# A change to a kernel

A Trainium2 kernel in Tile. Each change is traced through the code before it is run; then its result is given, and at the end why.

## The inputs

From the reference program:

~~~python
D_MODEL = 2048
BATCH = 1
SEQ = 512
DEPTH = 2
N_MIXERS = 2
N_RET_LAYERS = (DEPTH + 1) // 2
N_MLA_LAYERS = DEPTH // 2
EPS = 1e-6
ROPE_BASE = 10000.0
BLOCK = 128
RET_HEADS = 8
RET_DK = D_MODEL // RET_HEADS
RET_DV = 2 * RET_DK
RET_WIDTH = RET_HEADS * RET_DV
RET_QK = RET_HEADS * RET_DK
RET_IN = 2 * RET_QK + 2 * RET_WIDTH
MLA_HEADS = 16
MLA_NOPE = 128
MLA_ROPE = 64
MLA_V = 128
MLA_Q_RANK = 512
MLA_KV_RANK = 512
MLA_WIDTH = MLA_HEADS * MLA_V
MLA_IN = MLA_Q_RANK + MLA_KV_RANK + MLA_ROPE + MLA_WIDTH
kernel_name = "hybrid_retention_mla_adaln"
_drawn_inputs = setup_inputs
def setup_inputs(seed: int = 0) -> dict:
    key = jax.random.key(seed)
    ks = jax.random.split(key, 18)
    def w(k, shape, fan_in, gain=1.0):
        return jax.random.normal(k, shape, jnp.float32) * (gain * fan_in ** -0.5)
    def gain(k, shape):
        return 1.0 + 0.05 * jax.random.normal(k, shape, jnp.float32)
    x = jax.random.normal(ks[0], (BATCH, SEQ, D_MODEL), jnp.float32)
    c = jax.random.normal(ks[1], (BATCH, D_MODEL), jnp.float32)
    start = jax.random.randint(ks[2], (BATCH, 1), 0, 1024, dtype=jnp.int32)
    positions = start + jnp.arange(SEQ, dtype=jnp.int32)[None, :]
    return {
        "x": x,
        "c": c,
        "positions": positions,
        "ada_w": w(ks[3], (DEPTH, D_MODEL, 3 * D_MODEL), D_MODEL, 0.5),
        "ada_b": 0.01 * jax.random.normal(ks[4], (DEPTH, 3 * D_MODEL), jnp.float32),
        "norm_g": gain(ks[5], (DEPTH, D_MODEL)),
        "ret_w_in": w(ks[6], (N_RET_LAYERS, D_MODEL, RET_IN), D_MODEL),
        "ret_gn_g": gain(ks[7], (N_RET_LAYERS, RET_WIDTH)),
        "ret_w_out": w(ks[8], (N_RET_LAYERS, RET_WIDTH, D_MODEL), RET_WIDTH),
        "mla_w_in": w(ks[9], (N_MLA_LAYERS, D_MODEL, MLA_IN), D_MODEL),
        "mla_q_norm_g": gain(ks[10], (N_MLA_LAYERS, MLA_Q_RANK)),
        "mla_w_uq": w(ks[11], (N_MLA_LAYERS, MLA_Q_RANK, MLA_HEADS * (MLA_NOPE + MLA_ROPE)), MLA_Q_RANK),
        "mla_kv_norm_g": gain(ks[12], (N_MLA_LAYERS, MLA_KV_RANK)),
        "mla_w_ukv": w(ks[13], (N_MLA_LAYERS, MLA_KV_RANK, MLA_HEADS * (MLA_NOPE + MLA_V)), MLA_KV_RANK),
        "mla_w_out": w(ks[14], (N_MLA_LAYERS, MLA_WIDTH, D_MODEL), MLA_WIDTH),
        "final_norm_g": gain(ks[15], (D_MODEL,)),
    }
def setup_inputs(seed=0):
    import zlib
    import numpy as np
    out = dict(_drawn_inputs(seed))
    spreads = {}
    factors = {'ada_b': 5.757,
     'norm_g': 2.897,
     'ret_gn_g': 5.685,
     'mla_q_norm_g': 8.0,
     'mla_kv_norm_g': 8.0}
    for name, (base, spread) in spreads.items():
        noise = np.random.default_rng([zlib.crc32(name.encode()), seed]).standard_normal(out[name].shape)
        drawn = base * np.exp(spread * noise) if base else spread * noise
        out[name] = jnp.asarray(drawn.astype(out[name].dtype))
    for name, factor in factors.items():
        out[name] = (out[name] * factor).astype(out[name].dtype)
    return out
~~~

## The kernel

This version passes the check below. Parts that the changes do not touch are left out, as marked.

~~~python
import math
from contextlib import ExitStack, contextmanager
import concourse.bass as bass
import concourse.tile as tile
from concourse import mybir
from concourse.masks import make_causal_mask, make_identity
from concourse._compat import with_exitstack
F32 = mybir.dt.float32
F32R = mybir.dt.float32r
I32 = mybir.dt.int32
AF = mybir.ActivationFunctionType
ALU = mybir.AluOpType
AX = mybir.AxisListType
P = 128
T = 512
NT = T // P
D = 2048
KD = D // P
EPS = 1e-6
RH = 8
# ... lines 21 to 62 left out
):
    nc = tc.nc
    PE, ACT, DVE, POOL = nc.tensor, nc.scalar, nc.vector, nc.gpsimd
    x = x[0]
    w_ret_in, w_ret_out = ret_w_in[0], ret_w_out[0]
    w_mla_in, w_uq, w_ukv, w_mla_out = mla_w_in[0], mla_w_uq[0], mla_w_ukv[0], mla_w_out[0]
    base = ctx.enter_context(tc.tile_pool(name="base", bufs=1))
    psum = ctx.enter_context(tc.tile_pool(name="psum", bufs=4, space=bass.MemoryType.PSUM))
    dram = ctx.enter_context(tc.tile_pool(name="dram", bufs=1, space=bass.MemoryType.DRAM))
    qk_d = dram.tile([RH * T, T], F32, name="qk_d")
# ... lines 73 to 78 left out
    def big(name, dt=F32R):
        return base.tile([P, 2, T], dt, tag="big", bufs=16, name=name)
    def k4(name, dt=F32R):
        return base.tile([P, 2, T], dt, tag="k4", bufs=8, name=name)
    def k4b(name, dt=F32R):
        return base.tile([P, 2, T], dt, tag="k4b", bufs=4, name=name)
    def tmp(name, shape=(P, T)):
        return base.tile(list(shape), F32, tag="tmp", bufs=6, name=name)
    def acc(name):
        return psum.tile([P, T], F32, tag="acc", bufs=4, name=name)
    def aux(name):
        return psum.tile([P, T], F32, tag="aux", bufs=4, name=name)
    def small(name, n=1):
        return base.tile([P, n], F32, tag="small", bufs=24, name=name)
# ... lines 93 to 105 left out
        DVE.tensor_scalar(out=v, in0=src, scalar1=mul, scalar2=EPS, op0=ALU.mult, op1=ALU.add)
        r = small(f"{name}_r", n)
        POOL.tensor_tensor(out=r, in0=v, in1=mhalf[:, :n], op=ALU.pow)
# ... lines 109 to 112 left out
    def load_w(parts, a, b, name, later=None, where=None):
        raw = base.tile([P, a, b], F32, tag="raw", bufs=3, name=f"{name}_raw")
        for dst, src in parts:
            nc.sync.dma_start(dst(raw), src)
        where = where or (("whi", 3), ("wlo", 3))
        hi, lo = (
            base.tile([P, a, b], F32R, tag=tag, bufs=n, name=f"{name}_{p}") for p, (tag, n) in zip(("hi", "lo"), where)
# ... lines 120 to 125 left out
    def rows(w, u, n, c0, cn):
        return w[u * n * P : (u + 1) * n * P, c0 : c0 + cn].rearrange("(k p) n -> p k n", p=P)
    def whole(raw):
        return raw
    def mm3(o, lhs, rhs, first, last, seeded=False):
        PE.matmul(o, lhs[0], rhs[0], start=first and not seeded, stop=False, skip_group_check=seeded)
        PE.matmul(o, lhs[0], rhs[1], start=False, stop=False, skip_group_check=seeded)
        return PE.matmul(o, lhs[1], rhs[0], start=False, stop=last, skip_group_check=seeded)
    def chunk(units, banks, lhs, rhs, evac, tail=1, order=None, seeded=False):
        nu, nb = len(units), len(banks)
# ... lines 136 to 138 left out
        for ui, (load, kts) in enumerate(units[: nu - tail]):
            w = load()
            steps = [(ki, b) for ki in range(len(kts)) for b in order]
            if ui == 0:
                steps = [(ki, b) for b in order for ki in range(len(kts))]
# ... lines 144 to 178 left out
    a_col = [base.tile([P, KD], F32, name=f"a_col{i}") for i in range(2)]
    b_col = [base.tile([P, KD], F32, name=f"b_col{i}") for i in range(2)]
# ... lines 181 to 195 left out
        ACT.activation(hf, src, AF.Identity, bias=bi, scale=sc)
# ... lines 197 to 199 left out
    def rotary_tables(cos, sin, col, signed, name, queue, place=None):
# ... lines 201 to 205 left out
        DVE.tensor_scalar(out=r, in0=r, scalar1=rt[:, col : col + 1], scalar2=None, op0=ALU.mult)
        magic = 1.5 * 2.0**23
        DVE.tensor_scalar(out=k, in0=r, scalar1=1.0 / (2 * math.pi), scalar2=magic, op0=ALU.mult, op1=ALU.add)
        DVE.tensor_scalar(out=k, in0=k, scalar1=-magic, scalar2=None, op0=ALU.add)
        yield
        DVE.tensor_scalar(out=kh, in0=k, scalar1=magic * 2048, scalar2=None, op0=ALU.add)
        DVE.tensor_scalar(out=kh, in0=kh, scalar1=-magic * 2048, scalar2=None, op0=ALU.add)
        DVE.tensor_sub(k, k, kh)
        yield
        rest, step = 2 * math.pi, 2.0**-9
# ... lines 216 to 223 left out
        DVE.tensor_scalar(out=r, in0=r, scalar1=lim, scalar2=-lim, op0=ALU.min, op1=ALU.max)
        DVE.scalar_tensor_tensor(out=k, in0=r, scalar=-1.0, in1=r, op0=ALU.mult, op1=ALU.max)
        yield
        ACT.activation(sin, r, AF.Sin)
        ACT.activation(cos, k, AF.Sin, bias=rt[:, 3:4], scale=-1.0)
# ... lines 229 to 246 left out
    hT = [None] * KD
    crow = ones[:, 0:1]
    NU = KD // 2
# ... lines 250 to 257 left out
    def first_load(kind, u):
        cn = 512
        tags = (("k4b", 4), ("k4b", 4)) if kind == "g" else (("whi", 3), ("wlo", 3))
        raw = base.tile([P, 2, cn], F32, tag="raw", bufs=3, name=f"{kind}0_{u}_raw")
        c0 = {"v": 4096, "g": 8192}.get(kind)
        for dst, src in qk_parts(0, u) if kind == "qk" else [(whole, rows(w_ret_in, u, 2, c0, cn))]:
            nc.sync.dma_start(dst(raw), src)
        def prepare():
            hl = [base.tile([P, 2, cn], F32R, tag=t, bufs=n, name=f"{kind}0_{u}_{t}{i}") for i, (t, n) in enumerate(tags)]
            ACT.copy(hl[0], raw)
            loaded[kind, u] = hl
            return lambda: DVE.tensor_sub(hl[1], raw, hl[0].bitcast(F32))
# ... lines 270 to 296 left out
    def make_first(kt):
        k1 = slice(kt, kt + 1)
        ACT.activation(b_col[0][:, k1], mods[kt, 0], AF.Identity, bias=bias_c[0][:, k1])
        ACT.activation(a_col[0][:, k1], mods[kt, 1], AF.Identity, bias=bias1[:, k1], scale=norm_c[0][:, k1])
        hT[kt] = big(f"hT_{kt}")
        return make_h(0, kt, xT[kt // 2][:, kt % 2, :], hT[kt])
    def swap(old, new):
        old_banks, back = banks.get(old, [None] * 4), partial.pop(new, [None] * 4)
        partial[old], banks[new] = [], []
        for b in range(4):
            if old is not None:
                keep = l0p.tile([P, T], F32, tag="part", bufs=5, name=f"part_{old}_{len(loaded)}_{b}")
# ... lines 309 to 326 left out
    def product(kind, kt, b, n):
        lhs, rhs = first_sets[kind][1](loaded[kind, kt // 2], kt, b)
        i, j = ((0, 0), (0, 1), (1, 0))[n] if kind == "v" else ((0, 0), (1, 0), (0, 1))[n]
        PE.matmul(
            banks[kind][b], lhs[i], rhs[j], start=kt + n == 0, stop=kt == KD - 1 and n == 2, skip_group_check=True,
        )
# ... lines 333 to 349 left out
    xT = [k4(f"x_{u}", F32) for u in range(NU)]
# ... lines 351 to 356 left out
    def load_mods(kt, which=range(2)):
# ... lines 358 to 386 left out
    def add_squares(u, first, last):
        for t in range(NT):
            PE.matmul(
                x_sums[:, t : t + 1], sq[u][:, 0, t * P : (t + 1) * P], crow, start=first and t == 0, stop=last,
                skip_group_check=True,
# ... lines 392 to 423 left out
        POOL.tensor_tensor(out=r, in0=v, in1=mhalf, op=ALU.pow)
# ... lines 425 to 451 left out
    low = queued(make_first, 0)
# ... lines 453 to 456 left out
    def load_unit(u):
        here, there = ("qk", "v") if u % 2 == 0 else ("v", "qk")
# ... lines 459 to 464 left out
    def prepare(u):
        here, there = ("qk", "v") if u % 2 == 0 else ("v", "qk")
        if u > 1:
            queued(normalise, u)
        for s in range(2):
            queued(sum_mod, 2 * u, s)
        queued(sum_mod, 2 * u + 1, 0)
        low_here = queued(prepares[here, u])
        queued(low_here)
        low = queued(make_first, 2 * u)
        queued(sum_mod, 2 * u + 1, 1)
        queued(low)
        low_g, low_there = (queued(prepares[kind, u]) for kind in ("g", there))
        low = queued(make_first, 2 * u + 1)
        for fn in (low_g, low_there, low):
            queued(fn)
# ... lines 481 to 483 left out
    banks["g"] = [aux(f"g0_{b}") for b in range(4)]
# ... lines 485 to 487 left out
    low = queued(prepares["qk", 0])
    queued(low)
    queued(swap, "v", "qk")
    queued(sum_mod, 1, 1)
    low = queued(make_first, 1)
    queued(products, "qk", 0)
    queued(normalise, 1)
    queued(low)
    queued(products, "qk", 1)
    queued(products, "g", 1)
    queued(swap, "qk", "v")
    prepare(1)
    queued(products, "v", 1)
    for u in range(1, NU):
        here, there = ("qk", "v") if u % 2 == 0 else ("v", "qk")
        more = u + 1 < NU
        if more:
            load_unit(u + 1)
        for kt in (2 * u, 2 * u + 1):
            queued(products, here, kt)
        for kt in (2 * u, 2 * u + 1):
            queued(products, "g", kt)
        if more:
            queued(swap, here, there)
            prepare(u + 1)
        else:
            queued(hand_over)
        if u == NU - 2:
            for _ in range(8):
                queued(next, tables)
        queued(bank_products, there, u)
    qk0, g0 = banks["qk"], banks["g"]
    def keep_rows(ps, dst_d, r0, name, func=AF.Identity, own=None):
        st = lpp.tile([P, T], F32, tag="st", bufs=2, name=name) if own is None else own(name)
        ACT.activation(st, ps, func)
        POOL.dma_start(dst_d[r0 : r0 + P, :], st)
    H = T // 2
    def sums_tile(n, more):
        shape = [P, 2, 2, H]
        if n < 8:
            return base.tile(shape, F32R, tag="k4", bufs=8, name=f"sums_{n}")
# ... lines 529 to 545 stand in the diff
            kt, half = n
            o = half * H + b * P
# ... lines 548 to 559 stand in the diff
        def step(u):
            w = {}
            def load():
                w["raw"] = base.tile([P, kn, cn], F32, tag="raw", bufs=3, name=f"{name}_{u}_r")
                for dst, src in parts(u):
                    nc.sync.dma_start(dst(w["raw"]), src)
            def prepare():
                w["hl"] = [
                    base.tile([P, kn, cn], F32R, tag=tag, bufs=3, name=f"{name}_{u}_{tag[1]}") for tag in ("whi", "wlo")
                ]
                split(w["raw"], *w["hl"])
            def multiply():
                if u == 0:
                    for b in range(n):
                        banks[b] = take(f"{name}_{b}")
                order = [(ki, b) for ki in range(kn) for b in range(n)]
                if u in (0, nu - 1):
                    order = [(ki, b) for b in range(n) for ki in range(kn)]
                for ki, b in order:
                    last = u == nu - 1 and ki == kn - 1
                    kt = u * kn + ki
                    mm3(banks[b], lhs(w["hl"], ki, kt, b), rhs(w["hl"], ki, kt, b), kt == 0, last, seeded)
            def follow():
                if u == nu - 1:
                    for b in range(n):
                        evac(b, banks[b])
            res = Step(load, prepare, multiply, follow, **{k: v(u) for k, v in kw.items()})
            res.w, res.banks = w, banks
            return res
        return [step(u) for u in range(nu)]
    def halves(t, n):
        return tuple((t[0][:, j, :], t[1][:, j, :]) for j in range(n))
    def turns(raw_tags, part_tags):
        n = [0, 0]
        def raw_tile(shape, name):
            n[0] += 1
            pool, tag, bufs = raw_tags[n[0] % len(raw_tags)]
            return pool().tile(shape, F32, tag=tag, bufs=bufs, name=f"{name}_r")
        def part_tiles(shape, name):
            n[1] += 1
            pool, tags, bufs = part_tags[n[1] % len(part_tags)]
            return [pool().tile(shape, F32R, tag=tag, bufs=bufs, name=f"{name}_{p}") for p, tag in zip("hl", tags)]
        return raw_tile, part_tiles
    def seven_steps(h, block, form, raw_tile, part_tiles, finish, rows):
        x_, s_, y_, z_, m1, m4, m5 = ([None] * 2 for _ in range(7))
        def product(banks, n, u, w, first):
            for b in range(2):
                a = form(n, u, b)
                PE.matmul(banks[b], a[0], w[0], start=first, stop=False, skip_group_check=True)
                PE.matmul(banks[b], a[0], w[1], start=False, stop=False, skip_group_check=True)
                PE.matmul(banks[b], a[1], w[0], start=False, stop=True, skip_group_check=True)
        def put_by(ps, name):
            m = tmp(name)
            ACT.copy(m, ps)
            return m
        def step(second, u):
            n = f"vg{h}_{int(second)}{u}"
            w = {}
            def load():
                e_shape = [P, T] if second else [P, 2, T]
                if second:
                    w["o"], w["e"] = raw_tile([P, 2, T], f"{n}o"), raw_tile(e_shape, f"{n}e")
                    nc.sync.dma_start(w["o"], block(2 * u + 1, slice(0, 2)))
                    nc.sync.dma_start(w["e"], block(2 * u, 1))
                else:
                    w["e"], w["o"] = raw_tile(e_shape, f"{n}e"), raw_tile([P, 2, T], f"{n}o")
                    nc.sync.dma_start(w["e"], block(2 * u, slice(0, 2)))
                    nc.sync.dma_start(w["o"], block(2 * u + 1, slice(0, 2)))
            def prepare():
                e, o = w["e"], w["o"]
                if not second:
                    eh, el = part_tiles([P, 2, T], f"{n}e")
                    DVE.tensor_sub(e[:, 1, :], e[:, 1, :], e[:, 0, :])
                    ACT.copy(eh, e)
                    DVE.tensor_sub(o[:, 1, :], o[:, 1, :], e[:, 1, :])
                    DVE.tensor_sub(o[:, 0, :], o[:, 0, :], o[:, 1, :])
                    DVE.tensor_sub(el, e, eh.bitcast(F32))
                    oh, ol = part_tiles([P, 2, T], f"{n}o")
                    ACT.copy(oh, o)
                    DVE.tensor_sub(ol, o, oh.bitcast(F32))
                    w["b11"], w["t1"] = halves((eh, el), 2)
                    w["t4"], w["t2"] = halves((oh, ol), 2)
                else:
                    oh, ol = part_tiles([P, 2, T], f"{n}o")
                    ACT.copy(oh, o)
                    DVE.tensor_sub(e, o[:, 1, :], e)
                    DVE.tensor_sub(ol, o, oh.bitcast(F32))
                    eh, el = part_tiles([P, T], f"{n}e")
                    ACT.copy(eh, e)
                    DVE.tensor_sub(el, e, eh.bitcast(F32))
                    w["b21"], w["b22"] = halves((oh, ol), 2)
                    w["t3"] = (eh, el)
            def multiply():
                if not second:
                    if u == 0:
                        for f, l, t in ((acc, x_, "x"), (acc, s_, "s"), (aux, z_, "z"), (aux, y_, "y")):
                            l[:] = [f(f"{t}{h}_{b}") for b in range(2)]
                    forms = [(x_, (0, 0), "b11"), (s_, 1, "t1"), (z_, (1, 1), "t4"), (y_, 2, "t2")]
                    if u == KD // 2 - 1:
                        forms = [forms[i] for i in (0, 3, 1, 2)]
                else:
                    forms = [(x_, (1, 0), "b21"), (y_, 3, "t3"), (s_, 4, "b22")]
                    if u == KD // 2 - 1:
                        forms = [forms[i] for i in (0, 2, 1)]
                for banks, f, k in forms:
                    product(banks, f, u, w[k], not second and u == 0)
            def follow():
                if not second and u == KD // 2 - 1:
                    m1[:] = [put_by(x_[b], f"m1_{h}_{b}") for b in range(2)]
                    for b in range(2):
                        DVE.tensor_add(y_[b], y_[b], m1[b])
                    m5[:] = [put_by(s_[b], f"m5_{h}_{b}") for b in range(2)]
                    for b in range(2):
                        DVE.tensor_add(s_[b], y_[b], m5[b])
                if second and u == 0:
                    m4[:] = [put_by(z_[b], f"m4_{h}_{b}") for b in range(2)]
                if second and u == KD // 2 - 1:
# ... lines 677 to 682 stand in the diff
            for b in range(2):
                keep_rows(x_[b], v_d, h * T + b * P, f"v{h}_st{b}")
            for b in range(2):
                keep_rows(s_[b], g_d, h * T + b * P, f"g{h}_st{b}", AF.Silu, tmp)
            for b in range(2):
                r0 = h * T + (2 + b) * P
                DVE.tensor_add(m4[b], m4[b], y_[b])
                POOL.dma_start(v_d[r0 : r0 + P, :], m4[b])
                DVE.tensor_add(m5[b], m5[b], y_[b])
                ACT.activation(m5[b], m5[b], AF.Silu)
                POOL.dma_start(g_d[r0 : r0 + P, :], m5[b])
# ... lines 694 to 700 stand in the diff
        ((lambda: lpp, "own_r", 3), (lambda: base, "raw", 3)),
        ((lambda: lpp, ("own_h", "own_l"), 1), *3 * ((lambda: base, ("whi", "wlo"), 3),)),
    )
    def staged1(name):
        f = lpp.tile([P, 4, H], F32, tag="own_r", bufs=3, name=name)
        return f[:, 0:2, :], f[:, 2:4, :]
    def more1(shape, name):
        return lpp.tile(shape, F32R, tag="sums", bufs=4, name=name)
    def qk_parts_of(h):
        return lambda u: qk_parts(h, u)
    def in_turn(i):
        return None if i % 2 else tmp
    def qk_steps(h, **kw):
        return plain_steps(
            8, 2, qk_parts_of(h), 512, f"qk{h}", acc, 4,
# ... lines 716 to 726 stand in the diff
        for i, sect, part in pieces:
            name = f"mod_{i}_{sect}_{part}"
            mc = base.tile([P, 2, 8], F32, tag="mod_c", bufs=2, name=f"{name}_c")
            for b in range(8):
                for j in range(2):
                    tag, bufs = buffers[n % len(buffers)]
                    n += 1
                    aw = pool.tile([P, 2, T], F32, tag=tag, bufs=bufs, name=f"{name}_{b}{j}")
                    r0 = sect * D + (8 * part + b) * P
                    nc.sync.dma_start(
                        aw, ada_t[i, r0 : r0 + P, j * 1024 : (j + 1) * 1024].rearrange("p (a n) -> p a n", a=2)
                    )
                    def add(aw=aw, j=j, b=b, mc=mc, what=(i, sect, part)):
                        DVE.scalar_tensor_tensor(
                            out=aw, in0=aw, scalar=1.0, in1=silu_c[j], op0=ALU.mult, op1=ALU.mult,
# ... lines 742 to 746 left out
    def use_modulation(i, sect, part, mc):
        both = small(f"mod_{i}_{sect}_{part}_s", 8)
        DVE.tensor_add(both, mc[:, 0, :], mc[:, 1, :])
        if sect == 2:
            cols = slice(part * 8, part * 8 + 8)
# ... lines 752 to 754 left out
    def load_c(pool, tag, bufs):
        halves_ = [pool.tile([P, 2, T], F32, tag=tag, bufs=bufs, name=f"c_{tag}{j}") for j in range(2)]
        for j, half in enumerate(halves_):
# ... lines 758 to 762 left out
    def token_sums(ps, ss, n0, n):
        for t in range(n0, n0 + n):
            PE.matmul(ps[:, t : t + 1], ss[:, t * P : (t + 1) * P], crow, start=True, stop=True)
    def token_factors(ps, n0, n, name):
        r = rsqrt(ps[:, n0 : n0 + n], n, 1.0 / D, name)
        diag = tmp(f"{name}_diag")
# ... lines 769 to 773 left out
    def spread(ps, diag, n0, n):
        for t in range(n):
            PE.matmul(ps[:, (n0 + t) * P : (n0 + t + 1) * P], ones, diag[:, t * P : (t + 1) * P], start=True, stop=True)
    pools = {}
    def l1_tile(tag, bufs, name, shape=(P, T), dt=F32):
        return pools["l1"].tile(list(shape), dt, tag=tag, bufs=bufs, name=name)
# ... lines 780 to 784 left out
    def rope_half(b1, b2, second, dst, name):
        cos, sin = rotary
        t1, t2 = (tmp(f"{name}_t{i}") for i in range(2))
        DVE.tensor_mul(t1, b1, sin if second else cos)
        DVE.tensor_mul(t2, b2, cos if second else sin)
        (DVE.tensor_add if second else DVE.tensor_sub)(t1, t1, t2)
        split(t1, dst[:, 0, :], dst[:, 1, :])
    def retention(h, own, own2=None):
        raws, sg, qk, v, s_hl, aside, ys, yn = {}, [], [], [], [], {}, [], []
        def fetch(key, tag, src_d, r0):
            raws[key] = l1_tile(tag, 4, f"{key}_{h}_r")
            nc.sync.dma_start(raws[key], src_d[r0 : r0 + P, :])
# ... lines 797 to 875 left out
        def form_input():
            for j, ps in enumerate(aside["yT"]):
                if j % 2 == 0:
                    hi, lo = (big(f"o1_{p}{h}_{j}") for p in "hl")
# ... lines 880 to 915 left out
    block = []
# ... lines 917 to 933 left out
        kt = 4 * r + b
# ... lines 935 to 945 left out
        kt = 4 * r + b
        nc.sync.dma_start(o1_res[b, r], x_t[kt // 2, :, kt % 2, :])
    def x1_out(r, b, half=None):
        kt = 4 * r + b
# ... lines 950 to 965 left out
    def o1_unit(n, r, u, kn, cn, where=(("whi", 3), ("wlo", 3))):
        w = []
        def load():
            w.append(base.tile([P, kn, cn], F32, tag="raw", bufs=3, name=f"o1_{n}_{r}_{u}_r"))
            nc.sync.dma_start(w[0], rows(w_ret_out[2 * n * T : 2 * (n + 1) * T], u, kn, r * T, cn))
        def prepare():
            hl = [base.tile([P, kn, cn], F32R, tag=t, bufs=b, name=f"o1_{n}_{r}_{u}_{t}{i}") for i, (t, b) in enumerate(where)]
            split(w[0], *hl)
            w[:] = hl
        return w, (load, prepare)
    def o1_product(n, w, kt, ki, b, r, c0=0, cols=slice(0, T), last=False):
        a = [p[:, kt % 2, cols] for p in o1_in[n, kt // 2]]
        o = o1_banks[n, r, b][:, cols]
        first = n == 0 and kt == 0
        for i, j in ((0, 0), (0, 1), (1, 0)):
            PE.matmul(
                o, w[i][:, ki, c0 + b * P : c0 + (b + 1) * P], a[j], start=first and i + j == 0, stop=last and i == 1,
                skip_group_check=True,
            )
    def round_steps(n, r, done):
        res = []
        for u in range(NU1):
            w, unit = o1_unit(n, r, u, 2, T)
            step = Step()
            step.units = [unit]
            def multiply(u=u, w=w):
                order = [(ki, t) for ki in range(2) for t in range(NT)]
                if u in (0, NU1 - 1):
                    order = [(ki, t) for t in range(NT) for ki in range(2)]
                for ki, t in order:
                    if (n, r, t) not in o1_banks:
                        seed(n, r, t)
                    o1_product(n, w, 2 * u + ki, ki, t, r, last=u == NU1 - 1 and ki == 1)
            def follow(u=u):
# ... lines 1000 to 1013 left out
    for n in range(3):
        block = []
        cols = range(4) if n % 2 == 0 else range(3, -1, -1)
        for r, after in zip(cols, [*cols[1:], None]):
# ... lines 1018 to 1021 left out
    def outs(r, blocks, half=None):
# ... lines 1023 to 1029 left out
    block = round_steps(3, 3, lambda b: None) + round_steps(3, 2, lambda b: None)
    block[3].follow = lambda: outs(3, range(4))
# ... lines 1032 to 1035 left out
    block[7].follow = second_out
# ... lines 1037 to 1044 left out
    for u in range(4):
        step = Step()
        step.units = [[wide[0]], [wide[1]], [wide[2], wide[4]], [wide[3], wide[5]]][u]
        step.units = [unit for _, unit in step.units]
        step.multiply = lambda u=u: [o1_product(3, wide[u][0], u, 0, b, r, r * T) for r, b in order]
# ... lines 1050 to 1064 left out
    h2 = [None] * KD
    def h2_pair(u, half):
        cols = slice(half * H, (half + 1) * H)
        sides = []
        for kt in (2 * u, 2 * u + 1):
# ... lines 1070 to 1076 left out
            hi, lo = (h2[kt][:, a, cols] for a in range(2))
# ... lines 1078 to 1087 left out
        for u, half in which:
# ... lines 1089 to 1130 left out
    for i, (multiply, follow) in enumerate(
        (
            (tail0, lambda: outs(1, range(4), 0)), (tail1, lambda: outs(0, range(4), 0)),
            (tail2, None), (tail3, None),
        )
    ):
        step = Step(multiply=multiply, follow=follow)
        step.units = [wide[u][1] for u in (6, 7)] if i == 0 else []
        block.append(step)
    def write_whole(b):
        some = o1_in[3, 0][0]
# ... lines 1142 to 1155 left out
    def next_tables():
        if not mla_tables:
            pair = [rot(pools["l1"], f"mla_{n}") for n in ("cos", "sin")]
# ... lines 1159 to 1167 left out
    def l2_tile(tag, bufs, name, shape=(P, T), dt=F32):
        return pools["l2"].tile(list(shape), dt, tag=tag, bufs=bufs, name=name)
    def g2_steps(gi, **kw):
        def evac(b, ps):
            sgs = l2_tile("sg", 3, f"sgs_{gi}_{b}")
            ACT.activation(sgs, ps, AF.Silu)
            r0 = (gi * 4 + b) * P
# ... lines 1175 to 1180 left out
    def ga_half(u, th):
        if u == 0 and th == 0:
            for b in range(4):
                ga[0].banks[b] = acc(f"g2_0_{b}")
        cols = slice(th * H, (th + 1) * H)
        hi, lo = ga[u].w["hl"]
        for ki in range(2):
            for b in range(4):
                o = ga[0].banks[b][:, cols]
                for i, (w, a) in enumerate(((hi, 0), (hi, 1), (lo, 0))):
                    PE.matmul(
                        o, w[:, ki, b * P : (b + 1) * P], h2[2 * u + ki][:, a, cols],
                        start=u + th + ki + i == 0, stop=False, skip_group_check=True,
                    )
    def kr_load():
        kr["raw"] = base.tile([P, KD, 64], F32, tag="raw", bufs=3, name="kr_raw")
        nc.sync.dma_start(kr["raw"], w_mla_in[:, 1024:1088].rearrange("(k p) n -> p k n", p=P))
    def kr_prepare():
        kr["w"] = [base.tile([P, 8, 2, 64], F32R, tag="k4b", bufs=4, name=f"kr_w{i}") for i in range(2)]
        for i, w in enumerate(kr["w"]):
            split(kr["raw"][:, 8 * i : 8 * i + 8, :], w[:, :, 0, :], w[:, :, 1, :])
    def kr_products():
        kr["ps"] = aux("kr_ps")
        for kt in range(KD):
            for a in range(2):
                PE.matmul(
                    kr["ps"], kr["w"][kt // 8][:, kt % 8].rearrange("p j n -> p (j n)"), h2[kt][:, a, :],
                    start=kt + a == 0, stop=kt == KD - 1 and a == 1,
                )
    def kr_sum():
        other, kr["sum"] = tmp("kr_other"), l2_tile("o2", 2, "kr_sum")
        for i in range(2):
            ACT.copy(other[64 * i : 64 * i + 64, :], kr["ps"][64 - 64 * i : 128 - 64 * i, :])
        DVE.tensor_add(kr["sum"], kr["ps"], other)
    def rope_quads(ps, t1, name):
        sw = tmp(f"{name}_sw")
        for qd in range(4):
            ACT.copy(sw[32 * qd : 32 * qd + 32, :], ps[32 * (qd ^ 1) : 32 * (qd ^ 1) + 32, :])
# ... lines 1219 to 1232 left out
    front = [Step() for _ in range(3)]
    steps[-1].units = ga[0].units
    front[0].units = ga[1].units
    front[1].units = ga[2].units
    front[0].multiply = front0
    front[1].multiply = lambda: (ga_half(2, 0), ga_half(0, 1), queued(h2_pairs, (3, 0), (3, 1), (4, 0)))
    front[2].multiply = lambda: (ga_half(1, 1), ga_half(2, 1), queued(h2_pairs, (4, 1), (5, 0), (5, 1)))
    steps += front + ga[3:]
    ga[3].beside["form"].append(lambda: h2_pairs((6, 0), (6, 1)))
    ga[4].beside["form"].append(lambda: h2_pairs((7, 0), (7, 1)))
    ga[6].units.append((kr_load, kr_prepare))
    ga[6].beside["multiply"].append(kr_products)
    ga[7].beside["form"].append(kr_sum)
    g1 = g2_steps(1)
    g1[0].beside["form"].append(kr_rope)
    steps += g1
    def staged2(name):
        f = [l2_tile("pp", 5, f"{name}{i}", (P, 2, H)) for i in range(2)]
        return f
# ... lines 1252 to 1258 stand in the diff
            latent[n] = [l2_tile(*(("pp", 5) if n == "q" or t == 3 else ("sg", 3)), f"{n}_{t}") for t in range(NT)]
        for n, ps in (("q", x_), ("kv", s_)):
            for b in range(2):
                ACT.copy(latent[n][b], ps[b])
        for b in range(2):
            DVE.tensor_add(latent["q"][2 + b], m4[b], y_[b])
            DVE.tensor_add(latent["kv"][2 + b], m5[b], y_[b])
    qn_s = base.tile([P, NT], F32, name="qn_s")
    def latent_norm(n):
        if n == "q":
            DVE.tensor_scalar(out=qn_s, in0=qn_c, scalar1=192.0**-0.5, scalar2=None, op0=ALU.mult)
        ss = small(f"ss_{n}", NT)
        for t in range(NT):
            ACT.activation(tmp(f"{n}_sq{t}"), latent[n][t], AF.Square, accum_out=ss[:, t : t + 1])
        latent[n, "r"] = rsqrt(ss, NT, 1.0 / 512, f"{n}_r")
    def latent_scale(n):
        for t in range(NT):
            r, v = latent[n, "r"][:, t : t + 1], latent[n][t]
            if t % 2:
                ACT.activation(v, v, AF.Identity, scale=r)
            else:
                DVE.tensor_scalar(out=v, in0=v, scalar1=r, scalar2=None, op0=ALU.mult)
    def latent_transposes(n):
        latent[n, "ps"] = []
        for j in range(4):
            ps = aux(f"{n}T_{j}")
            for t in range(NT):
                PE.transpose(ps[:, t * P : (t + 1) * P], latent[n][t][:, j * P : (j + 1) * P], ident)
            latent[n, "ps"].append(ps)
    def latent_parts(n, g_c):
        latent[n, "T"] = []
        for j, ps in enumerate(latent[n, "ps"]):
            dst = k4(f"{n}T_{j}")
            ACT.activation(dst[:, 0, :], ps, AF.Identity, scale=g_c[:, j : j + 1])
# ... lines 1293 to 1298 left out
    turns2 = turns(
        ((lambda: pools["l2"], "bw", 2), (lambda: base, "raw", 3)),
        ((lambda: pools["l2"], ("bm", "bm"), 2), *3 * ((lambda: base, ("whi", "wlo"), 3),)),
    )
    steps += seven_steps(
        "c", lambda kt, j: wc[kt * P : (kt + 1) * P, j, :], lambda n, u, b: form(h2, sums2, n, u, b), *turns2,
        latent_rows, lambda second, u: 0,
    )
    g23 = g2_steps(2, rows=lambda u: 2) + g2_steps(3, rows=lambda u: 2)
    for i, n, g_c in ((0, "q", qn_s), (1, "kv", kvn_c)):
        g23[i].beside["form"].append(lambda n=n: latent_norm(n))
        g23[i + 1].beside["form"].append(lambda n=n: latent_scale(n))
        g23[2 + 2 * i].beside["multiply"].append(lambda n=n: latent_transposes(n))
        g23[3 + 2 * i].beside["form"].append(lambda n=n, g_c=g_c: latent_parts(n, g_c))
    steps += g23
    NPR = MH // 2
    heads2, krope = {}, []
    def parted(src, hi, lo):
        ACT.copy(hi, src)
        return lambda: DVE.tensor_sub(lo, src, hi.bitcast(F32))
    def rope_swap(ps, name):
        sw = tmp(f"{name}_sw")
        for qd in range(4):
            ACT.copy(sw[32 * qd : 32 * qd + 32, :], ps[32 * (qd ^ 1) : 32 * (qd ^ 1) + 32, :])
        return sw
    def rope_own(ps, name):
        t1 = tmp(f"{name}_t1")
# ... lines 1326 to 1339 left out
    def unit_load(kind, pr, u):
        cn = 384 if kind == "uq" else 512
        raw = unit_raw[kind, pr, u] = base.tile([P, 2, cn], F32, tag="raw", bufs=3, name=f"{kind}_{pr}_{u}_r")
        w = w_uq if kind == "uq" else w_ukv
        nc.sync.dma_start(raw, rows(w, u, 2, pr * cn, cn))
    def unit_prepare(kind, pr, u):
        raw = unit_raw.pop((kind, pr, u))
        cn, tags = (384, (("whi", 3), ("wlo", 3))) if kind == "uq" else (512, 2 * (("k4b", 4),))
        hi, lo = unit_parts[kind, pr, u] = [
            base.tile([P, 2, cn], F32R, tag=t, bufs=n, name=f"{kind}_{pr}_{u}_{i}") for i, (t, n) in enumerate(tags)
# ... lines 1350 to 1370 left out
    def next_unit(kind):
        if unit_state[1] == len(unit_order) or unit_order[unit_state[1]][0] != kind:
            return lambda: None
        low = queued(unit_prepare, *unit_order[unit_state[1]])
# ... lines 1375 to 1381 left out
        for kt in range(4):
# ... lines 1383 to 1385 left out
        for kt in range(4):
# ... lines 1387 to 1467 left out
    def attention_step(pr):
# ... lines 1469 to 1476 left out
        low = next_unit("ukv")
# ... lines 1478 to 1492 left out
        low = next_unit("ukv") if here else lambda: None
# ... lines 1494 to 1499 left out
        low = queued(part_pair, nx, "uq", 0)
        queued(rope_turn, t1, sw)
        queued(low)
        low = queued(part_pair, nx, "uq", 1)
# ... lines 1504 to 1509 left out
        for low in lows:
            queued(low)
        queued(rope_lows, t1, both["qr"])
        for b in range(2):
            queued(uk_products, nx, b)
            low = queued(part_pair, nx, "uk", b)
            low_w = next_unit("uq")
            queued(low)
            low_w()
        if here:
# ... lines 1520 to 1522 left out
            for low in [queued(sp1, j) for j in range(3)]:
                queued(low)
# ... lines 1525 to 1533 left out
    first = Step(multiply=lambda: (queued(krope_parts), attention_step(-1)))
    first.units = [unit("ukv", 0, 0)]
    steps[-1].units += [unit("uq", 0, u) for u in range(2)]
    steps.append(first)
    for pr in range(NPR - 1):
        steps.append(Step(multiply=lambda pr=pr: attention_step(pr)))
    def all_rows():
        pieces = [(i, s_, n) for i, s_ in ((0, 2), (1, 0)) for n in range(2)]
        yield from later_modulation(pieces, load_c(lpp, "bm", 2), lpp, [("bw", 2)])
        while "l1" not in pools:
            yield None
        l1p = pools["l1"]
        yield from later_modulation([(1, 1, n) for n in range(2)], load_c(l1p, "odd1", 2), l1p, [("odd0", 2)])
        while "l2" not in pools:
            yield None
        yield from later_modulation(
            [(1, 2, n) for n in range(2)], load_c(base, "k4b", 4), pools["l2"], [("bw", 2), ("pt", 4), ("pt", 4)]
        )
    later = all_rows()
    loads = [load for step in steps for load, _ in step.units]
    fetched = []
    def prepare_for(i):
        units = steps[i].units if i < len(steps) else ()
        with behind(V_, A_):
            for _, prepare in units:
                prepare()
        return len(units)
    with behind(S_):
        for load in loads[:3]:
            load()
    n_loaded = 3
    n_prepared = prepare_for(0)
    queued(next, tables)
    for n, t in enumerate(ret_tables):
        POOL.dma_start(tables_d[n * P : (n + 1) * P, :], t)
    l0.__exit__(None, None, None)
    lp = tc.tile_pool(name="lp", bufs=1)
    lpp = lp.__enter__()
    for b in range(4):
        queued(keep_rows, qk0[b], qk_d, b * P, f"qk0_st{b}", AF.Identity, in_turn(b))
    for b in range(4):
        queued(keep_rows, g0[b], g_d, b * P, f"g0_st{b}", AF.Silu, tmp)
    for i, step in enumerate(steps):
        if i == n_p:
            lp.__exit__(None, None, None)
            l1 = tc.tile_pool(name="l1", bufs=1)
            pools["l1"] = l1.__enter__()
        if i == n_l2:
            l1.__exit__(None, None, None)
# ... lines 1583 to 1589 stand in the diff
                pool, tables, n0 = (pools["l1"], rotary, 0) if i == n_p else (pools["l2"], rotary2, 2)
                for n, name in enumerate(("cos", "sin")):
                    tables.append(rot(pool, f"{name}_{n0}"))
                    nc.sync.dma_start(tables[n], tables_d[(n0 + n) * P : (n0 + n + 1) * P, :])
            for load in step.beside["load"]:
                load()
        n_prepared += prepare_for(i + 1)
        with behind(V_, A_):
            for form_ in step.beside["form"]:
                form_()
        with behind(T_):
            step.multiply()
        with behind(T_):
            for multiply in step.beside["multiply"]:
                multiply()
        with behind(V_, A_):
            for add in fetched:
# ... lines 1607 to 1613 stand in the diff
                    fetched += [f for f in (next(later, None),) if f is not None]
        with behind(V_, A_, T_):
            step.follow()
    for adds in (fetched, later):
        for add in adds:
            add()
    l2p = pools["l2"]
    last = [attend(2 * NPR - 2 + s) for s in range(2)]
    def scored(pieces):
        scores, exps, normalise = pieces[:3]
        pieces[5]()
        for i in range(NT):
            scores(i)
            exps(i)
        normalise()
# ... lines 1629 to 1635 left out
    scored(last[0])
    l2_hooks = {
        0: lambda: scored(last[1]), 1: lambda: transposed(last[0]),
        2: lambda: (valued(last[0]), transposed(last[1])), 3: lambda: valued(last[1]),
    }
    x2 = [k4(f"x2_{j}", F32) for j in range(KD // 2)]
    ss2 = l2p.tile([P, T], F32, tag="o2", bufs=2, name="x2_ss")
    o2_in, o2_res = {}, {}
    def o2_hooks(i):
        l2_hooks.get(i, lambda: None)()
    def o2_parts(r, u):
# ... lines 1647 to 1649 left out
        hi, lo = k4b(f"o2_h{r}_{u}"), k4b(f"o2_l{r}_{u}")
        split(o2_in[u], hi, lo)
        return hi, lo
    o2_split = {}
    def o2_unit(r, u, kn, cn, where=None):
        wt = load_w([(whole, rows(w_mla_out, u, kn, r * T, cn))], kn, cn, f"o2_w{r}_{u}", where=where)
# ... lines 1656 to 1659 left out
    def o2_moving(w, kt, cols=slice(0, T)):
        return tuple(a[:, kt % 2, cols] for a in w[1])
    def o2_out(kt, ps, half=None):
        cols = slice(0, T) if half is None else slice(half * H, (half + 1) * H)
        if kt not in o2_res:
# ... lines 1665 to 1672 left out
        sq = ss2 if kt == 0 else tmp(f"x2_sq{kt}_{half}")[:, cols]
        ACT.activation(sq, v, AF.Square)
        ACT.activation(v, v, AF.Identity, scale=final_c[:, kt : kt + 1])
# ... lines 1676 to 1680 left out
    for r in range(2):
        run(
            chunk(
                [(lambda u=u: o2_unit(r, u, 2, T), [2 * u, 2 * u + 1]) for u in range(KD // 2)],
                [(acc, aux)[r](f"o2_{r}_{b}") for b in range(4)],
# ... lines 1686 to 1713 left out
    def factor_sums(half, more=None):
# ... lines 1715 to 1732 left out
    def final(half, j, engine=DVE, factor=None):
# ... lines 1734 to 1801 left out
        args.append(nc.dram_tensor(name, a.shape, _mybir.dt.from_np(a.dtype), kind="ExternalInput").ap())
# ... lines 1803 to 1808 left out
~~~

## The check

Each version is built for the chip and then run in the instruction-level simulator with its race detector on. The run must end, and the outputs must be finite and agree with the reference within bounds. A version can fail by a data race, a semaphore race, a deadlock, NaN or inf, wrong values, a read of memory that it has not written, or a refusal by the build. The simulator fills memory that was never written with NaN and refuses most reads of bytes that still belong to an earlier tile. Tile gives a tile its slot at its first write; tiles of one tag take their slots in the order in which the code first writes them, while other ready work may be reordered; a deadlock over slots is found when the kernel is built.

## Change 1, to the kernel above

~~~diff
--- before.py
+++ after.py
@@ -529,17 +529,24 @@
         if n < 12:
             return base.tile(shape, F32R, tag="k4b", bufs=4, name=f"sums_{n}")
         return more(shape, f"sums_{n}")
-    def form_sums(u, acts, sums, staged, more):
+    def sum_slot(n, more):
+        return sums_tile((n - 8) % KD, more)
+    def again(f, kt):
+        k1 = slice(kt, kt + 1)
+        ACT.activation(f, xT[kt // 2][:, kt % 2, :], AF.Identity, bias=b_col[0][:, k1], scale=a_col[0][:, k1])
+    def added(f, kt):
+        DVE.tensor_add(f, h2[kt][:, 0, :].bitcast(F32), h2[kt][:, 1, :].bitcast(F32))
+    def form_sums(u, whole_h, sums, staged, more, slot):
         e, o = (tmp(f"h_{2 * u + i}_f") for i in range(2))
         for f, kt in ((e, 2 * u), (o, 2 * u + 1)):
-            DVE.tensor_add(f, acts[kt][:, 0, :].bitcast(F32), acts[kt][:, 1, :].bitcast(F32))
+            whole_h(f, kt)
         f = staged(f"sums_{u}_f")
         DVE.tensor_add(f[0][:, 0, :], e[:, H:], o[:, H:])
         DVE.tensor_sub(f[0][:, 1, :], f[0][:, 0, :], e[:, :H])
         DVE.tensor_sub(f[1][:, 0, :], e[:, :H], e[:, H:])
         DVE.tensor_sub(f[1][:, 1, :], o[:, :H], f[0][:, 1, :])
         for i in range(2):
-            s = sums[2 * u + i] = sums_tile(2 * u + i, more)
+            s = sums[2 * u + i] = slot(2 * u + i, more)
             split(f[i], s[:, :, 0, :], s[:, :, 1, :])
     def form(acts, sums, n, u, b):
         if isinstance(n, tuple):
@@ -548,12 +555,17 @@
             return tuple(acts[2 * u + kt][:, a, o : o + P] for a in range(2))
         s = sums[2 * u + (n - 1) // 2]
         return tuple(s[:, (n - 1) % 2, a, b * P : (b + 1) * P] for a in range(2))
-    wvg = w_ret_in[:, 4096:12288].rearrange("k (j n) -> k j n", j=2)
+    def form_half(acts, sums, n, u):
+        if isinstance(n, tuple):
+            kt, half = n
+            return tuple(acts[2 * u + kt][:, a, half * H : (half + 1) * H] for a in range(2))
+        s = sums[2 * u + (n - 1) // 2]
+        return tuple(s[:, (n - 1) % 2, a, :] for a in range(2))
     class Step:
         def __init__(self, load=None, prepare=None, multiply=None, follow=None, rows=0, sums=None):
             self.units = [(load, prepare)] if load else []
             self.multiply, self.follow = multiply, follow or (lambda: None)
-            self.rows, self.sums = rows, sums
+            self.rows, self.sums, self.ahead = rows, sums, 3
             self.beside = {"load": [], "form": [], "multiply": []}
     def plain_steps(nu, kn, parts, cn, name, take, n, lhs, rhs, evac, seeded=False, **kw):
         banks = {}
@@ -677,6 +689,101 @@
                     finish(x_, s_, y_, m4, m5)
             return Step(load, prepare, multiply, follow, rows=rows(second, u))
         return [step(second, u) for second in (False, True) for u in range(KD // 2)]
+    def narrow_steps(name, half_of, form, raw_tile, side_tile, part_tiles, keep, rows):
+        m = [None] * 8
+        put = {}
+        def bank(i):
+            m[i] = (aux if i in (1, 5, 7) else acc)(f"{name}_m{i}")
+        def product(i, n, u, w, first):
+            f = form(n, u)
+            for b in range(2):
+                o, (hi, lo) = m[i][:, b * H : (b + 1) * H], (a[:, b * P : (b + 1) * P] for a in w)
+                for k, (p, q) in enumerate(((hi, f[0]), (hi, f[1]), (lo, f[0]))):
+                    PE.matmul(o, p, q, start=first and b + k == 0, stop=k == 2, skip_group_check=True)
+        def parts(src, shape, n):
+            hi, lo = part_tiles(shape, n)
+            ACT.copy(hi, src)
+            return (hi, lo), lambda: DVE.tensor_sub(lo, src, hi.bitcast(F32))
+        def quarter(g):
+            b11 = {}
+            def step(kind, load, prepare, forms, u0, nu, follow=None):
+                w = {}
+                def ready():
+                    w["p"] = prepare()
+                def multiply():
+                    for i, n, j in forms:
+                        if u0 == 0:
+                            bank(i)
+                        for u in range(nu):
+                            product(i, n, u0 + u, tuple(t[:, u, :] if j is None else t[:, j, u, :] for t in w["p"]), u0 + u == 0)
+                res = Step(load, ready, multiply, follow, rows=rows(kind))
+                res.ahead = 5
+                return res
+            def load_b11():
+                b11["r"] = side_tile([P, 4, H], f"{name}_b11_{g}")
+                nc.sync.dma_start(b11["r"], half_of(0, 0, 4 * g, 4))
+            def prepare_b11():
+                hl, low = parts(b11["r"], [P, 4, H], f"{name}_b11_{g}")
+                low()
+                return hl
+            res = [step("b11", load_b11, prepare_b11, [(1, (0, 0), None)], 4 * g, 4)]
+            for s in range(2):
+                res += pair(g, s, step, b11)
+            return res
+        def pair(g, s, step, b11):
+            u0, t, shape = 4 * g + 2 * s, {}, [P, 2, 2, H]
+            last = u0 == KD // 2 - 2
+            def load_o():
+                t["o"] = raw_tile(shape, f"{name}_o{u0}")
+                for j in range(2):
+                    nc.sync.dma_start(t["o"][:, j], half_of(1, j, u0, 2))
+            def prepare_o():
+                hl, low = parts(t["o"], shape, f"{name}_o{u0}")
+                low()
+                return hl
+            def load_a():
+                t["e"] = raw_tile(shape, f"{name}_e{u0}")
+                nc.sync.dma_start(t["e"][:, 0], half_of(0, 1, u0, 2))
+            def prepare_a():
+                a = t["a"] = side_tile(shape, f"{name}_a{u0}")
+                DVE.tensor_sub(a[:, 0], t["e"][:, 0], b11["r"][:, 2 * s : 2 * s + 2])
+                DVE.tensor_sub(a[:, 1], t["o"][:, 1], a[:, 0])
+                hl, low = parts(a, shape, f"{name}_a{u0}")
+                DVE.tensor_sub(t["e"][:, 0], t["o"][:, 1], t["e"][:, 0])
+                DVE.tensor_sub(t["e"][:, 1], t["o"][:, 0], a[:, 1])
+                low()
+                return hl
+            def prepare_b():
+                hl, low = parts(t["e"], shape, f"{name}_b{u0}")
+                low()
+                return hl
+            def after_o():
+                put["1"] = tmp(f"{name}_p1")
+                ACT.copy(put["1"], m[1])
+                c11 = tmp(f"{name}_c11")
+                DVE.tensor_add(c11, m[2], put["1"])
+                keep(0, 0, c11)
+            def after_a():
+                p1, p5, v = put["1"], tmp(f"{name}_p5"), tmp(f"{name}_v")
+                ACT.copy(p5, m[5])
+                DVE.tensor_add(p1, m[6], p1)
+                DVE.tensor_add(v, p1, p5)
+                DVE.tensor_add(v, m[3], v)
+                keep(0, 1, v)
+                put["5"] = p5
+            def after_b():
+                p1, p5 = put["1"], put["5"]
+                DVE.tensor_add(p1, m[7], p1)
+                DVE.tensor_add(p5, p1, p5)
+                keep(1, 1, p5)
+                DVE.tensor_add(p1, m[4], p1)
+                keep(1, 0, p1)
+            return [
+                step("o", load_o, prepare_o, [(2, (1, 0), 0), (3, 4, 1)], u0, 2, after_o if last else None),
+                step("a", load_a, prepare_a, [(5, 1, 0), (6, 2, 1)], u0, 2, after_a if last else None),
+                step("b", lambda: None, prepare_b, [(7, 3, 0), (4, (1, 1), 1)], u0, 2, after_b if last else None),
+            ]
+        return quarter(0) + quarter(1)
     def heads_steps(h):
         wvg = w_ret_in[:, 4096:12288].rearrange("k (j n) -> k j n", j=2)
         def finish(x_, s_, y_, m4, m5):
@@ -694,7 +801,7 @@
         return seven_steps(
             h, lambda kt, j: wvg[kt * P : (kt + 1) * P, j, h * T : (h + 1) * T],
             lambda n, u, b: form(hT, sums1, n, u, b), *turns1, finish,
-            lambda second, u: int(second and (u % 2 == 1 or (h > 4 and u > 0))),
+            lambda second, u: int(second and u > 0),
         )
     sums1, sums2 = {}, {}
     turns1 = turns(
@@ -716,11 +823,31 @@
             lambda w, ki, kt, b: w_block(w, ki, b), lambda w, ki, kt, b: act_row(hT[kt]),
             lambda b, ps: keep_rows(ps, qk_d, (4 * h + b) * P, f"qk{h}_st{b}", own=in_turn(b)), **kw,
         )
-    steps = qk_steps(1, sums=lambda u: {1: 0, 2: 1, 4: 2, 5: 3, 6: 4}.get(u))
-    steps += qk_steps(2, rows=lambda u: 1, sums=lambda u: {0: 5, 2: 6, 4: 7}.get(u))
+    def narrow_qk(h):
+        n_raw = [0]
+        qk_w = [
+            w_ret_in[:, 2048 * j + 256 * h : 2048 * j + 256 * (h + 1)].rearrange("(u e p) n -> e p u n", e=2, p=P)
+            for j in range(2)
+        ]
+        def keep(half, j, c):
+            r0 = (4 * h + 2 * j) * P
+            POOL.dma_start(
+                qk_d[r0 : r0 + 2 * P, half * H : (half + 1) * H].rearrange("(b p) t -> p b t", p=P),
+                c.rearrange("p (b t) -> p b t", b=2),
+            )
+        return narrow_steps(
+            f"qk{h}", lambda e, j, u0, n: qk_w[j][e][:, u0 : u0 + n, :], lambda n, u: form_half(hT, sums1, n, u),
+            lambda shape, name: base.tile(shape, F32, tag="raw", bufs=3, name=f"{name}_r"),
+            lambda shape, name: lpp.tile(shape, F32, tag="own_r", bufs=3, name=f"{name}_r"),
+            turns1[1], keep, lambda kind: 0,
+        )
+    steps = qk_steps(5, sums=lambda u: u)
     for h in range(1, RH):
-        if 2 < h < 6:
-            steps += qk_steps(h, rows=lambda u: 1)
+        if h < 5:
+            block = narrow_qk(h)
+            for i in (0, 2, 3, 6):
+                block[i].rows = 1
+            steps += block
         steps += heads_steps(h)
     def later_modulation(pieces, silu_c, pool, buffers):
         n = 0
@@ -1252,7 +1379,7 @@
     def more2(shape, name):
         return l2_tile("pt", 4, name, shape, F32R)
     for u, step in enumerate((ga[5], ga[7], g1[0], g1[2], g1[3], g1[5], g1[6], g1[7])):
-        step.beside["form"].append(lambda u=u: form_sums(u, h2, sums2, staged2, more2))
+        step.beside["form"].append(lambda u=u: form_sums(u, added, sums2, staged2, more2, sums_tile))
     latent = {}
     def latent_rows(x_, s_, y_, m4, m5):
         for n, tag, bufs in (("q", "pp", 5), ("kv", "sg", 3)):
@@ -1583,7 +1710,7 @@
             l2 = tc.tile_pool(name="l2", bufs=1)
             pools["l2"] = l2.__enter__()
         with behind(S_):
-            while n_loaded < min(n_prepared + 3, len(loads)):
+            while n_loaded < min(n_prepared + step.ahead, len(loads)):
                 loads[n_loaded]()
                 n_loaded += 1
             if i in (n_p, n_l2):
@@ -1607,7 +1734,7 @@
                 add()
             fetched = []
             if step.sums is not None:
-                form_sums(step.sums, hT, sums1, staged1, more1)
+                form_sums(step.sums, again, sums1, staged1, more1, sum_slot)
         if i + 1 < len(steps):
             for _ in range(steps[i + 1].rows):
                 with behind(S_):
~~~

### Trace

1. The hunks, in order.
 - `sum_slot`, `again`, `added`; `form_sums` gains `whole_h` and `slot`. Touches tags "k4", "k4b", "sums", "tmp", and reads of `xT`, `a_col[0]`, `b_col[0]`.
 - `form_half` is added; the outer `wvg` is dropped; `Step` gains `ahead = 3`.
 - `narrow_steps`: seven products per qk head in PSUM tags "acc" and "aux", with SBUF tags "raw", "own_r", "whi"/"wlo", "own_h"/"own_l", "tmp".
 - The rows lambda of `heads_steps` changes.
 - `narrow_qk` is added, `qk_steps(5, ...)` comes first, and narrow blocks stand before heads 1 to 4.
 - The `form_sums` call for `h2` passes `added` and `sums_tile`.
 - The load loop uses `step.ahead`; the `form_sums` call for layer 0 passes `again` and `sum_slot`.

2. Do the sums find room while `xT` is still read? `(n - 8) % KD` maps n=0..3 to 8..11 ("k4b"), 4..7 to 12..15 ("sums") and 8..15 to 0..7 ("k4", 8 slots, held by the eight `xT` tiles). At u=4 the tiles n=8,9 need `xT[0]` and `xT[1]`, whose last reads by `again` came at u=0 and u=1. At u=7 the tile n=15 needs `xT[7]`, which `again` reads into tmps before either split. Closed by `for f, kt in ((e, 2 * u), (o, 2 * u + 1))` standing ahead of `slot(...)`. The `ACT.activation` in `again` has the form of the printed line `ACT.activation(hf, src, AF.Identity, bias=bi, scale=sc)`. The body of `normalise` is left out.

3. Is the algebra right? Forms 1..4 are S1=A21+A22, S2=S1−A11, S3=A11−A21, S4=A12−S2. Weights: `a[:, 0]`=B12−B11=T1, `a[:, 1]`=B22−T1=T2, `e[:, 0]`=B22−B12=T3, `e[:, 1]`=B21−T2=−T4. `after_o` gives M1+M2. `after_a` gives M1+M6+M5+M3. `after_b` gives M1+M6+M7+M5 and M1+M6+M7+m4, where m4 already carries the minus sign. All four quadrants agree, and `keep` puts j at rows `(4 * h + 2 * j) * P` and halves in columns.

4. Do the accumulation flags hold? `start=first and b + k == 0` is true once per bank, at u=0, b=0, k=0. The other half-bank's first matmul finds cleared bits and overwrites, as the Trainium skill's PSUM page states for disjoint columns after one `first_mm`. Banks 2, 3, 6, 4 use four "acc" slots and 1, 5, 7 three of "aux". Each DVE add has at most one PSUM input (`DVE.tensor_add(c11, m[2], put["1"])`), so the one-PSUM-input rule holds. No fault here.

5. Part tiles: one pair per narrow step, two per heads step, over a cycle of one "own" and three "whi" pairs. Two adjacent steps hold at most four pairs, so the rotation itself does not jam.

6. Now the raw slots and the run-ahead. Local numbering for the h=1 block: 0 b11, 1 o, 2 a, 3 b, 4 o, 5 a, 6 b; then 7 b11', 8 o, 9 a, 10 b, 11 o, 12 a, 13 b. Heads steps follow at 14, 15, 16. Each step has one unit, since `step("b", lambda: None, ...)` passes a true `load`. On entering iteration i, `n_prepared` is i+1, so `n_loaded < min(n_prepared + step.ahead, ...)` with ahead 5 issues loads up to index i+5 before `prepare_for(i + 1)`.

7. Tag "own_r", 3 slots. Narrow blocks take it for `b11["r"]` at load and for `a` in `prepare_a`. Heads steps take it for every second raw tile: `raw_tags[n[0] % len(raw_tags)]` starts at 1, so in the non-second steps `e` goes to "raw" and `o` to "own_r". First quarter: b11 written at load; `a` of step 2 written in iteration 1; b11' (index 7) loaded in iteration 2; `a` of step 5 written in iteration 4, taking the first `a` slot. Three tiles, three slots: no trouble there.

8. Second quarter, same tag. The `a` of step 9 is written in iteration 8, when loads reach index 13, so no heads tile is ahead of it. Iteration 9 loads index 14 (H14 `o`), iteration 10 index 15 (H15 `o`), and iteration 11 index 16 (H16 `o`). Only after that load does iteration 11 call `prepare_for(12)`, whose `prepare_a` first writes `a` of step 12. First-write order is therefore b11', ..., `a`9, H14o, H15o, H16o, `a`12.

9. Can H16o and then `a`12 get slots? b11' is live until `DVE.tensor_sub(a[:, 0], t["e"][:, 0], b11["r"][:, 2 * s : 2 * s + 2])` of step 12, which writes `a`12 itself. With `a`9 freed, the three slots hold b11', H14o, H15o. H16o and `a`12 both need a release, so two must come, and b11' can supply none before `a`12 exists.

10. Could H14o and H15o be freed early by reordering? H14o is possible: its `oh` copy may land in "own_h", whose previous user is step 11. That frees one slot, for H16o. H15o needs `DVE.tensor_sub(o[:, 1, :], o[:, 1, :], e[:, 1, :])` with H15e, a "raw" tile. "raw" has 3 slots and the order o11, e12, H14e, H15e, so H15e needs one of the first three released.

11. Each of those three is followed.
 - o11 is read by `DVE.tensor_sub(a[:, 1], t["o"][:, 1], a[:, 0])`, which needs `a`12.
 - e12 is read by `prepare_a` of 12 and by `prepare_b` of 13, which need the same tile.
 - H14e is read by `ACT.copy(eh, e)`. Part call 15 picks index 3, a "whi" tile, which must be first written after step 12's "whi" tile (call 13, index 1), and that copy reads `a`12.

 So H15e waits on `a`12, H15o waits on H15e, and H16o's own readers wait in the same way behind "raw". `a`12 needs a slot from b11', H15o or H16o, each of which waits on `a`12. The cycle closes on every schedule that keeps first writes per tag in code order.

12. Other places. The `wvg` that remains is defined inside `heads_steps`, its visible user. The new rows lambda and `block[i].rows = 1` only change how often `later` is drawn; the left-out lines after it do not bear on the cycle. Names from `narrow_qk` carry h and u0, so they do not repeat.

13. Weighing: the algebra, PSUM flags, operand rules and sums slots close. The slot cycle on "own_r" and "raw" at the end of the first narrow block, made by `res.ahead = 5` running heads loads past the last `prepare_a`, is certain and would be met while slots are assigned at build. The forecast is a deadlock.

Verdict before the run: it deadlocks (chance of passing: 6 in 100).

### Result

The version deadlocked.

~~~text
DeadlockException: Deadlock detected!
Tile vg1_01e_r_2128 (needed by I-2130, InstDMACopy from kernel.py::638) is waiting for a slot of tag 'raw' of pool 'base' (bufs=3); all of that tag's slots are held by qk1_e6_r_2033, qk1_o6_r_2001, vg1_00e_r_2096.
Tile vg1_02o_r_2161 (needed by I-2163, InstDMACopy from kernel.py::639) is waiting for a slot of tag 'own_r' of pool 'lp' (bufs=3); all of that tag's slots are held by qk1_b11_1_r_1867, vg1_00o_r_2097, vg1_01o_r_2129.
If the tiles on a line above must be live at the same time, raise bufs= for their tag or give some of them another tag.
  line 1931, in kernel: with _tile.TileContext(nc) as tc:
~~~

## Trying a fix

Steps 8 to 11 found it. `vg1_02o` is H16o, kept from "own_r" by `qk1_b11_1`, `vg1_00o` and `vg1_01o`; `vg1_01e` is H15e, kept from "raw" by `qk1_o6`, `qk1_e6` and `vg1_00e`. `qk1_a6` must be written before H15o and H16o.

~~~diff
--- before.py
+++ after.py
@@ -784,5 +784,8 @@
                 step("b", lambda: None, prepare_b, [(7, 3, 0), (4, (1, 1), 1)], u0, 2, after_b if last else None),
             ]
-        return quarter(0) + quarter(1)
+        res = quarter(0) + quarter(1)
+        for s in res[-4:]:
+            s.ahead = 3
+        return res
     def heads_steps(h):
         wvg = w_ret_in[:, 4096:12288].rearrange("k (j n) -> k j n", j=2)
~~~

Iteration 9 still loads index 14, but 10 and 11 load nothing further, so `a` of step 12 follows H14o and takes the slot of `a` of step 9. H15 and H16 load in iterations 12 and 13, after `b11` can be released. All four narrow blocks get this order. The row draws stay 65 against 64 loads. The risk is a hidden second fault, such as a slot in "tmp" or a left-out reader of `xT`. Chance of passing: 77 in 100.

The patched version passed the check.

The run confirms that the version builds, ends and agrees with the reference in the simulator; the patched version was not run on a chip. The patch cures the fault and keeps `res.ahead = 5` on ten of each block's fourteen steps; it gives up the longer run-ahead on four. "Before H15o" is not shown to be a must: no run tried `a` between H15o and H16o. Nor was the value 3 on the last two steps tested alone.

## Why change 1 failed

The rule that decides is given with the check: a tag's tiles are first written in code order, so a tile cannot overtake an earlier one of its tag, and a slot whose last reader needs the later tile cannot come free before that tile has a slot of its own. Before the change a step's raw tiles were first written in its load, and the loads ran by a fixed `n_prepared + 3`. No `prepare` of a step in the printed code first wrote a tile of "raw" or "own_r", so none of these could queue for such a slot behind loads that ran ahead of it.

On a chip. The build stops while the instructions are being ordered, so no program exists and nothing reaches a chip.

The trace in hindsight. The trace's forecast was right, by the real cause. Steps 8 to 11 decided it, and the holders they derive match the message's two lists. Recounting the indices, the part-tile calls (index 12 is call 13, H14e call 15), the banks and the algebra agrees. Step 10's allowance that H14o's slot could be freed for H16o did not occur: `vg1_00o` is still held when the build stops. That allowance could not be settled with `behind` left out, and the cycle did not depend on it. Step 12 is wrong in saying that all names carry `h` and `u0`: the `b11` tiles carry `g`, and the banks and the `p1`, `p5`, `c11` and `v` tiles carry no `u0`. They still do not repeat, since each is made once per block. The failing version never ran, so its own result settled neither values nor flags; the patched version leaves both as they were and passes.

To carry over. When loads run ahead of a prepare that first-writes a tile of a tag those loads use, list that tag's first writes in code order, across the border to the next step kind too. Check at each one that a slot comes free without that tile or any later tile of the tag.
